# A change to a kernel

A Trainium2 kernel in Tile for eight cores. Each change is traced through the code before it is run; then its result is given, and at the end why.

## The inputs

From the reference program:

~~~python
D_MODEL = 1024
BATCH = 1
SEQ = 2048
DEPTH = 1
N_MIXERS = 3
EPS = 1e-6
CONV_WIDTH = 3
E_CONV = 2 * D_MODEL
HEAD_DIM = 64
ATT_HEADS = D_MODEL // HEAD_DIM
E_ATT = ATT_HEADS * HEAD_DIM
DILATION_PATTERNS = ((128, 1), (512, 4), (2048, 16))
N_DIL_GROUPS = len(DILATION_PATTERNS)
ATT_BLOCK = 128
REL_BUCKETS = 32
REL_MAX_DIST = 2048
NEG_INF = -1e30
E_SSM = D_MODEL
SSM_GROUP = 16
SSM_GROUPS = E_SSM // SSM_GROUP
SSM_STATE = 64
DT_MIN = 0.001
DT_MAX = 0.1
kernel_name = 'hybrid_conv_dilattn_s5_adaln_trunk'
_drawn_inputs = setup_float32
def setup_float32(seed: int = 0) -> dict:
    key = jax.random.key(0)
    ks = iter(jax.random.split(key, 64))
    def nrm(shape, scale):
        return jax.random.normal(next(ks), shape, jnp.float32) * scale
    D = D_MODEL
    inp = {}
    inp['x'] = nrm((BATCH, SEQ, D), 1.0)
    inp['c'] = nrm((BATCH, D), 1.0)
    inp['rel_bias'] = nrm((REL_BUCKETS, N_DIL_GROUPS * ATT_HEADS), 0.1)
    inp['final_g'] = 1.0 + nrm((D,), 0.01)
    def ada(prefix):
        inp[prefix + 'ada_w'] = nrm((D, 3 * D), 0.5 * D ** -0.5)
        inp[prefix + 'ada_b'] = nrm((3 * D,), 0.01)
    def conv_layer(prefix):
        ada(prefix)
        inp[prefix + 'w_in'] = nrm((D, 4 * E_CONV), D ** -0.5)
        inp[prefix + 'conv_w'] = nrm((CONV_WIDTH, E_CONV), CONV_WIDTH ** -0.5)
        inp[prefix + 'conv_b'] = nrm((E_CONV,), 0.01)
        inp[prefix + 'w_out'] = nrm((E_CONV, D), E_CONV ** -0.5)
    conv_layer('l0_')
    ada('l1_')
    inp['l1_w_in'] = nrm((D, (3 * N_DIL_GROUPS + 1) * E_ATT), D ** -0.5)
    inp['l1_w_out'] = nrm((E_ATT, D), E_ATT ** -0.5)
    ada('l2_')
    inp['l2_w_in'] = nrm((D, 2 * E_SSM), D ** -0.5)
    inp['l2_log_dt'] = jax.random.uniform(next(ks), (SSM_GROUPS,), jnp.float32, math.log(DT_MIN), math.log(DT_MAX))
    inp['l2_lambda_re'] = -0.5 + nrm((SSM_GROUPS, SSM_STATE), 0.01)
    inp['l2_lambda_im'] = math.pi * jnp.arange(SSM_STATE, dtype=jnp.float32)[None, :] + nrm((SSM_GROUPS, SSM_STATE), 0.01)
    inp['l2_b_re'] = nrm((SSM_GROUPS, SSM_STATE, SSM_GROUP), (2 * SSM_GROUP) ** -0.5)
    inp['l2_b_im'] = nrm((SSM_GROUPS, SSM_STATE, SSM_GROUP), (2 * SSM_GROUP) ** -0.5)
    inp['l2_c_re'] = nrm((SSM_GROUPS, SSM_GROUP, SSM_STATE), SSM_STATE ** -0.5)
    inp['l2_c_im'] = nrm((SSM_GROUPS, SSM_GROUP, SSM_STATE), SSM_STATE ** -0.5)
    inp['l2_d_skip'] = nrm((E_SSM,), 1.0)
    inp['l2_w_glu'] = nrm((E_SSM, E_SSM), E_SSM ** -0.5)
    inp['l2_b_glu'] = nrm((E_SSM,), 0.01)
    inp['l2_w_out'] = nrm((E_SSM, D), E_SSM ** -0.5)
    conv_layer('l3_')
    return inp
def setup_float32(seed=0):
    import zlib
    import numpy as np
    out = dict(_drawn_inputs(seed))
    spreads = {}
    factors = {'final_g': 35.599, 'l0_ada_b': 5.339, 'l0_conv_b': 26.422}
    for name, (base, spread) in spreads.items():
        noise = np.random.default_rng([zlib.crc32(name.encode()), seed]).standard_normal(out[name].shape)
        drawn = base * np.exp(spread * noise) if base else spread * noise
        out[name] = jnp.asarray(drawn.astype(out[name].dtype))
    for name, factor in factors.items():
        out[name] = (out[name] * factor).astype(out[name].dtype)
    return out
def setup_inputs():
    return {k: jnp.asarray(v).astype(jnp.bfloat16) for k, v in setup_float32(0).items()}
~~~

## The kernel

This version passes the check below.

~~~python
import numpy as np
import concourse.bass as bass
import concourse.tile as tile
from concourse import mybir
from concourse.libnrt import get_dma_mask_from_physical, logical_to_physical_core_id, PhysicalAddress
ACT = mybir.ActivationFunctionType
ALU = mybir.AluOpType
ENG = mybir.EngineType
BF = mybir.dt.bfloat16
F32 = mybir.dt.float32
GROUPS = [list(range(8))]
D, S, E = 1024, 2048, 2048
ROWS = S // 8
HALO = 2
KT = D // 128
ET = E // 128
EPS = 1e-6
CW = 256
NL = CW // 128
NARM = 512
EARLY_W = 2
SUBS = tuple((r, 32) for r in (32, 64, 96, 128, 160, 192, 0, 224))
WIDTHS = (128,) * 5 + (64, 64, 64)
def input_shard_spec():
    return {"l0_ada_w": (None, ("core_a", "core_b", "hbm")), "l0_ada_b": (("core_a", "core_b", "hbm"),)}
def kernel(tc, ins, outs):
    nc = tc.nc
    x, c, fg = ins["x"], ins["c"], ins["final_g"]
    ada_w, ada_b = ins["l0_ada_w"], ins["l0_ada_b"]
    w_in, conv_w, conv_b, w_out = ins["l0_w_in"], ins["l0_conv_w"], ins["l0_conv_b"], ins["l0_w_out"]
    xf = x[0]
    outf = outs[0][0]
    mask_d = nc.inline_tensor(np.repeat((np.arange(8) > 0).astype(np.float32)[:, None], 128, axis=1), "mask_c")
    def after(inst, *deps):
        for d in deps:
            tc.add_manual_dep(inst.ins, d.ins.name, mybir.DependencyInfo(mybir.DependencyClass.Sync, mybir.DependencyReason.DATA), reason="queue order")
    with (
        tc.tile_pool(name="const", bufs=1) as cp,
        tc.tile_pool(name="wts", bufs=4) as wp,
        tc.tile_pool(name="work", bufs=2) as kp,
        tc.tile_pool(name="psum", bufs=8, space=bass.MemoryType.PSUM) as pp,
    ):
        def ps():
            return pp.tile([128, 512], F32, name="ps", tag="ps")
        zero = cp.tile([128, 512], BF, name="zero")
        ones = cp.tile([1, 128], BF, name="ones")
        onec = cp.tile([128, 1], BF, name="onec")
        dum = cp.tile([1, 2], F32, name="dum")
        eps_t = cp.tile([128, 1], F32, name="eps_t")
        ident = cp.tile([128, 128], BF, name="ident")
        c_sb = cp.tile([8, 128], BF, name="c_sb")
        ada_sb = cp.tile([128, KT, 384], BF, name="ada_sb")
        adb_sb = cp.tile([128, 384], BF, name="adb_sb")
        x_sb = cp.tile([128, 2, D], BF, name="x_sb")
        mask = cp.tile([128, 1], F32, name="mask")
        rows_sb = cp.tile([64, 128], BF, name="rows_sb")
        wo = cp.tile([128, ET, D], BF, name="wo")
        g_q = {r: cp.tile([128, D * r // 128], BF, name=f"g_q{r}") for r in {r for _, r in SUBS}}
        sc = cp.tile([128, 8], BF, name="sc")
        mod3 = cp.tile([128, 3], BF, name="mod3")
        mine = cp.tile([3, 128], BF, name="mine")
        every = cp.tile([128, 8, 128], BF, name="every")
        ss = cp.tile([128, 2], F32, name="ss")
        sd = cp.tile([128, 2], F32, name="sd")
        rs = cp.tile([128, 2], F32, name="rs")
        junk = cp.tile([128, D], BF, name="junk")
        junk2 = cp.tile([128, D], BF, name="junk2")
        xn = cp.tile([128, 2, D], BF, name="xn")
        modc = cp.tile([128, 2, KT], F32, name="modc")
        hT = cp.tile([128, KT, ROWS], BF, name="hT")
        cv = cp.tile([128, 64], F32, name="cv")
        vlast = cp.tile([128, ET, HALO], F32, name="vlast")
        vall = cp.tile([128, 8, ET * HALO], F32, name="vall")
        vin = cp.tile([128, ET, HALO], F32, name="vin")
        vs = [cp.tile([128, HALO + ROWS], F32, name=f"v{i}") for i in range(2)]
        t2f = cp.tile([128, ET, HALO], BF, name="t2f")
        gzf = cp.tile([128, ET, HALO], BF, name="gzf")
        edge = [cp.tile([128, ET, HALO], F32, name=f"edge{i}") for i in range(2)]
        gate_bc = cp.tile([128, D], BF, name="gate_bc")
        yT = cp.tile([128, ET, ROWS], BF, name="yT")
        gats = [cp.tile([128, 8, D * r // 128], BF, name=f"gat{i}") for i, (_, r) in enumerate(SUBS)]
        xq = [cp.tile([128, D * r // 128], BF, name=f"xq{i}") for i, (_, r) in enumerate(SUBS[:-1])]
        mg = {r: cp.tile([128, r], F32, name=f"mg{r}") for r in {r for _, r in SUBS}}
        with tc.manual_schedule(engines={ENG.PE, ENG.Activation, ENG.DVE, ENG.Pool, ENG.SP}):
            nc.vector.memset(adb_sb[:], 0.0)
            nc.vector.memset(zero[:], 0.0)
            for v in vs:
                nc.gpsimd.memset(v[:, 0:HALO], 0.0)
            nc.vector.memset(onec[:], 1.0)
            nc.vector.memset(dum[:], 1.0)
            nc.vector.memset(ones[:], 1.0)
            nc.vector.memset(eps_t[:], EPS)
            nc.vector.memset(every[:], 0.0)
            nc.gpsimd.memset(ident[:], 1.0)
            nc.gpsimd.affine_select(out=ident[:], in_=ident[:], pattern=[[-1, 128]], compare_op=ALU.is_equal, fill=0.0, base=0, channel_multiplier=1)
            adv = ada_w.rearrange("(k p) n -> p k n", p=128)
            for h in range(2):
                nc.scalar.dma_start(out=ada_sb[:, 4 * h:4 * h + 4], in_=adv[:, 4 * h:4 * h + 4])
                if h == 0:
                    nc.scalar.dma_start(out=c_sb[:], in_=c[0].rearrange("(k p) -> k p", p=128))
            pid = nc.sync.partition_id()
            nc.scalar.dma_start(out=adb_sb[0:1, :], in_=ada_b.rearrange("(o n) -> o n", o=1))
            nc.sync.dma_start(out=mask[:], in_=mask_d[bass.ds(pid, 1), :].rearrange("o p -> p o"))
            nc.sync.dma_start(out=x_sb[:, 0, :], in_=xf[bass.ds(pid * ROWS, 128), :])
            nc.sync.dma_start(out=x_sb[:, 1, :], in_=xf[bass.ds(pid * ROWS + 128, 128), :])
            nc.scalar.activation(dum[:, 0:1], dum[:, 0:1], ACT.Silu)
            pw, pmod, pc, pm = (ps() for _ in range(4))
            def spin(n, w=256):
                for _ in range(n):
                    nc.tensor.matmul(pw[:, 0:w], lhsT=zero[:, 0:128], rhs=zero[:, 0:w], start=True, stop=True)
            wv = w_in.rearrange("(k p) (q e) -> p k q e", p=128, q=4)
            w_tiles = []
            late = []
            def load_chunk(j):
                wt = wp.tile([128, KT, 4, CW], BF, name="wt", tag="wt")
                sl = slice(j * CW, (j + 1) * CW)
                if j == 0:
                    for k in range(KT):
                        i = nc.sync.dma_start(out=wt[:, k], in_=wv[:, k, :, sl])
                        if k >= 1:
                            late.append(i)
                else:
                    for q in range(4):
                        nc.sync.dma_start(out=wt[:, :, q, :], in_=wv[:, :, q, sl])
                w_tiles.append(wt)
            load_chunk(0)
            nc.sync.dma_start(out=rows_sb[0:48, :], in_=conv_w.rearrange("t (e p) -> (t e) p", p=128))
            nc.sync.dma_start(out=rows_sb[48:64, :], in_=conv_b.rearrange("(e p) -> e p", p=128))
            load_chunk(1)
            pcb = pc[:].bitcast(BF)
            nc.tensor.transpose(pcb[:, 0:8], c_sb[:], ident[0:8, 0:8])
            nc.scalar.activation(sc[:], pcb[:, 0:8], ACT.Silu)
            nc.scalar.activation(dum[:, 1:2], dum[:, 0:1], ACT.Sqrt)
            nc.tensor.matmul(pmod[:, 8:16], lhsT=ones[0:1, :], rhs=ones[0:1, 0:8], start=True, stop=True)
            def modulation(k):
                for j in range(3):
                    js = slice(j * 128, (j + 1) * 128)
                    w, v = (ada_sb[:, k, js], sc[:, k:k + 1]) if k < KT else (adb_sb[:, js], onec[:])
                    nc.tensor.matmul(pm[:, j:j + 1], lhsT=w, rhs=v, start=(k == 0 and j == 0), stop=(k == KT), skip_group_check=j > 0)
            def sumsq(out_acc, src, scratch):
                nc.vector.scalar_tensor_tensor(scratch, src, 1.0, src, op0=ALU.mult, op1=ALU.mult, accum_out=out_acc)
            for k in range(KT + 1):
                modulation(k)
            spin(1, 384)
            pts = [ps(), ps()]
            def turned(t, k):
                bank = pts[t] if k >= EARLY_W else (pc, pm)[t]
                c0 = (k + 6 * (k < EARLY_W)) * 128
                return bank[:].bitcast(BF)[:, c0:c0 + 128]
            def transpose(t, ks):
                for k in ks:
                    nc.tensor.transpose(turned(t, k), xn[:, t, k * 128:(k + 1) * 128], ident[:])
            sb = cp.tile([128, 2], F32, name="sb")
            part = cp.tile([128, 2], F32, name="part")
            nd = (384, 256)
            def square_part(t):
                nc.scalar.activation(junk2[:, nd[t]:], x_sb[:, t, nd[t]:], ACT.Square, accum_out=ss[:, t:t + 1])
            def root(t):
                nc.vector.tensor_scalar(sb[:, t:t + 1], part[:, t:t + 1], 1.0 / D, EPS, op0=ALU.mult, op1=ALU.add)
                nc.scalar.activation(sd[:, t:t + 1], ss[:, t:t + 1], ACT.Sqrt, bias=sb[:, t:t + 1], scale=1.0 / D)
            square_part(0)
            nc.vector.tensor_copy(mod3[:], pm[:, 0:3])
            sumsq(part[:, 0:1], x_sb[:, 0, 0:nd[0]], junk[:, 0:nd[0]])
            pcm = pc[:].bitcast(BF)
            nc.tensor.transpose(pcm[0:3, 128:256], mod3[:], ident[:])
            trig = nc.vector.tensor_copy(mine[:], pcm[0:3, 128:256])
            root(0)
            square_part(1)
            spin(6)
            with tc.collective(replica_groups=GROUPS, shared_outs=[every[0:3]], sems=1) as cc:
                (recv,) = cc.sems
                inc = cc.remote_dma_broadcast_einops(every[0:3], mine[:], remote_sem=recv, repeat="R p n -> S p R n")
                cc.wait_inc(recv, inc, acquire=[every[0:3]])
            for i in late:
                after(i, trig)
            load_chunk(2)
            mod_d = nc.dram_tensor("mod_d", [1, 3 * D], BF)
            nc.sync.dma_start(out=mod_d[0].rearrange("(r p n) -> p r n", r=8, p=3), in_=every[0:3])
            load_chunk(3)
            nc.sync.dma_start(out=gate_bc[:], in_=mod_d[0:1, 2 * D:3 * D].broadcast_to([128, D]))
            for r in sorted({r for _, r in SUBS}):
                n, q = D * r // 128, 128 // r
                nc.sync.dma_start(out=g_q[r][:], in_=fg.rearrange("(q o n) -> q o n", q=q, o=1).broadcast_to([q, r, n]))
            wov = w_out.rearrange("(e p) d -> p e d", p=128)
            def load_wo(h):
                for e in (4 * h, 4 * h + 2):
                    nc.sync.dma_start(out=wo[:, e:e + 2, :], in_=wov[:, e:e + 2, :])
            for j in range(4, E // CW):
                if j in (4, 5, 7):
                    load_wo({4: 0, 5: 1, 7: 2}[j])
                load_chunk(j)
            load_wo(3)
            for i, (r0, r) in enumerate(SUBS[:-1]):
                q = 128 // r
                nc.sync.dma_start(out=xq[i][:], in_=xf[bass.ds(pid * ROWS + r0, r), :].rearrange("r (q n) -> q r n", q=q))
            sumsq(part[:, 1:2], x_sb[:, 1, 0:nd[1]], junk[:, 0:nd[1]])
            nc.vector.reciprocal(rs[:, 0:1], sd[:, 0:1])
            root(1)
            for h in range(2):
                hs = slice(h * 512, (h + 1) * 512)
                nc.vector.tensor_scalar(xn[:, 0, hs], x_sb[:, 0, hs], rs[:, 0:1], None, op0=ALU.mult)
            for r in range(8):
                nc.tensor.matmul(pmod[:, 3 * r:3 * r + 3], lhsT=every[:, r, :], rhs=ident[:, 0:3], start=False, stop=True, skip_group_check=True)
            transpose(0, range(KT))
            nc.vector.tensor_copy(modc[:].rearrange("p j k -> p (j k)"), pmod[:, 0:16])
            nc.vector.reciprocal(rs[:, 1:2], sd[:, 1:2])
            nc.vector.tensor_scalar(xn[:, 1, :], x_sb[:, 1, :], rs[:, 1:2], None, op0=ALU.mult)
            def modulate(t, k):
                dst = hT[:, k, t * 128:(t + 1) * 128]
                if k < 4 and (t == 1 or k >= EARLY_W):
                    nc.vector.tensor_scalar(dst, turned(t, k), modc[:, 1, k:k + 1], modc[:, 0, k:k + 1], op0=ALU.mult, op1=ALU.add)
                else:
                    nc.scalar.activation(dst, turned(t, k), ACT.Identity, bias=modc[:, 0, k:k + 1], scale=modc[:, 1, k:k + 1])
            for k in range(EARLY_W):
                modulate(0, k)
            def mm(dst, wt, k, q, l, start, stop, cols, **kw):
                nc.tensor.matmul(dst, lhsT=wt[:, k, q, l * 128:(l + 1) * 128], rhs=hT[:, k, cols], start=start, stop=stop, **kw)
            b0 = [ps() for _ in range(5)]
            jobs = [(b0[l], c0, q, l) for l in range(NL) for c0, q in ((0, 2), (ROWS, 3))]
            jobs += [(b0[2], 0, 0, 0), (b0[3], 0, 1, 0), (b0[4], 0, 0, 1)]
            def first_mm(jobs, k, lo, hi):
                for bank, c0, q, l in jobs:
                    first = k == 0 and lo == 0 and c0 == 0
                    mm(bank[:, c0 + lo:c0 + hi], w_tiles[0], k, q, l, first, first or k == KT - 1, slice(lo, hi), skip_group_check=not first)
            first_mm(jobs, 0, 0, 128)
            transpose(1, range(KT))
            for k in range(1, EARLY_W):
                first_mm(jobs, k, 0, 128)
            for k in range(EARLY_W):
                modulate(1, k)
            b0.append(ps())
            late_jobs = [(b0[5], 0, 1, 1)]
            for k in range(EARLY_W):
                first_mm(jobs, k, 128, ROWS)
                first_mm(late_jobs, k, 0, ROWS)
            for k in range(EARLY_W, KT):
                for t in range(2):
                    modulate(t, k)
            nc.scalar.activation(dum[:, 1:2], dum[:, 0:1], ACT.Silu)
            def finish(e, pu, pgc, pgz):
                gcs = kp.tile([128, ROWS], F32, name="gcs")
                nc.scalar.copy(gcs[:], pgc[:, 0:ROWS])
                v = vs[e % 2]
                nc.vector.tensor_tensor(v[:, HALO:], pu[:, 0:ROWS], gcs[:], op=ALU.mult)
                nc.gpsimd.tensor_copy(vlast[:, e, :], v[:, ROWS:])
                t0 = kp.tile([128, ROWS], F32, name="t0")
                nc.scalar.activation(t0[:], v[:, 0:ROWS], ACT.Identity, bias=cv[:, 48 + e:49 + e], scale=cv[:, e:e + 1])
                t1_ = kp.tile([128, ROWS], F32, name="t1_")
                nc.vector.scalar_tensor_tensor(t1_[:], v[:, 1:1 + ROWS], cv[:, 16 + e:17 + e], t0[:], op0=ALU.mult, op1=ALU.add)
                t2_ = kp.tile([128, ROWS], BF, name="t2_")
                nc.vector.scalar_tensor_tensor(t2_[:], v[:, 2:2 + ROWS], cv[:, 32 + e:33 + e], t1_[:], op0=ALU.mult, op1=ALU.add)
                sz = kp.tile([128, ROWS], F32, name="sz")
                nc.scalar.activation(sz[:], pgz[:, ROWS:2 * ROWS], ACT.Silu)
                gz = kp.tile([128, ROWS], BF, name="gz")
                nc.vector.tensor_tensor(gz[:], pgz[:, 0:ROWS], sz[:], op=ALU.mult)
                nc.vector.tensor_tensor(yT[:, e, :], gz[:], t2_[:], op=ALU.mult)
                return t2_, gz
            def keep_edge(e, t2_, gz):
                nc.gpsimd.tensor_copy(t2f[:, e, :], t2_[:, 0:HALO])
                nc.gpsimd.tensor_copy(gzf[:, e, :], gz[:, 0:HALO])
            def finish_edge(part):
                def tap(i, n):
                    return cv[:, i * ET:(i + 1) * ET].unsqueeze(2).broadcast_to([128, ET, n])
                e0, e1 = edge[0], edge[1][:, :, 0:1]
                if part == 0:
                    nc.vector.scalar_tensor_tensor(e0[:], vin[:], mask[:, 0:1], tap(0, HALO), op0=ALU.mult, op1=ALU.mult)
                    nc.vector.scalar_tensor_tensor(e1, vin[:, :, 1:2], mask[:, 0:1], tap(1, 1), op0=ALU.mult, op1=ALU.mult)
                    nc.vector.tensor_tensor(e0[:], e0[:], t2f[:], op=ALU.add)
                else:
                    nc.vector.tensor_tensor(e0[:, :, 0:1], e0[:, :, 0:1], e1, op=ALU.add)
                    nc.vector.tensor_tensor(yT[:, :, 0:HALO], e0[:], gzf[:], op=ALU.mult)
            def gate_wo(e0, e1):
                for e in range(e0, e1):
                    nc.vector.tensor_tensor(wo[:, e, :], wo[:, e, :], gate_bc[:], op=ALU.mult)
            gates = {6: (0, 1), 7: (1, 3), 8: (3, 5), 9: (5, 6), 10: (6, 8), 12: (8, 10), 13: (10, 12), 14: (12, 14), 15: (14, 16)}
            body = slice(0, ROWS)
            for j in range(E // CW):
                wt = w_tiles[j]
                if j == 0:
                    for k in range(EARLY_W, KT):
                        first_mm(jobs + late_jobs, k, 0, ROWS)
                    banks = [(b0[2], b0[3], b0[0]), (b0[4], b0[5], b0[1])]
                    cvp = ps()
                    cvb = cvp[:].bitcast(BF)
                    nc.tensor.transpose(cvb[:, 0:64], rows_sb[0:64, :], ident[0:64, 0:64])
                    nc.vector.tensor_copy(cv[:], cvb[:, 0:64])
                    for l in range(NL):
                        keep_edge(l, *finish(l, *banks[l]))
                else:
                    banks = [None] * NL
                    for q, l in ([(q, l) for q in range(4) for l in range(NL)] if j == 1 else [(q, l) for l in range(NL) for q in range(4)]):
                        if q == 0:
                            banks[l] = (ps(), ps(), ps())
                        dst = banks[l][0][:, 0:ROWS] if q == 0 else banks[l][1][:, 0:ROWS] if q == 1 else banks[l][2][:, (q - 2) * ROWS:(q - 1) * ROWS]
                        for k in range(KT):
                            mm(dst, wt, k, q, l, k == 0, k == KT - 1, body)
                        if q == 3:
                            e = j * NL + l
                            held = finish(e, *banks[l])
                            if e < ET - 1:
                                keep_edge(e, *held)
                            if e in gates:
                                gate_wo(*gates[e])
                if j == 2:
                    for r in sorted({r for _, r in SUBS}):
                        g = 128 // r
                        nc.gpsimd.tensor_copy(mg[r][:], ident[:, 0:r])
                        for b in range(1, g):
                            nc.gpsimd.tensor_tensor(mg[r][:], mg[r][:], ident[:, b * r:(b + 1) * r], op=ALU.add)
            nc.scalar.activation(dum[:, 1:2], dum[:, 0:1], ACT.Sqrt)
            with tc.collective(replica_groups=GROUPS, shared_outs=[vall[:]], sems=1) as cc:
                (recv,) = cc.sems
                inc = cc.remote_dma_broadcast_einops(vall[:], vlast[:].rearrange("p e h -> p (e h)"), remote_sem=recv, repeat="R p n -> S p R n")
                cc.wait_inc(recv, inc, acquire=[vall[:]])
            keep_edge(ET - 1, *held)
            nc.sync.dma_start(out=vin[:].rearrange("p e h -> p (e h)"), in_=vall[:, bass.ds((pid + 7) % 8, 1), :])
            SPLIT = 13
            def accumulate(i, po, lo, hi):
                r0, r = SUBS[i]
                t, c0 = r0 // 128, r0 % 128
                g, n = 128 // r, D * r // 128
                e0 = -1 if i == len(SUBS) - 1 else 0
                for e in range(e0 if lo == 0 else lo, hi):
                    for q in range(g):
                        lhsT = ident[:, c0:c0 + r] if e < 0 else yT[:, e, r0:r0 + r]
                        rhs = x_sb[:, t, q * n:(q + 1) * n] if e < 0 else wo[:, e, q * n:(q + 1) * n]
                        nc.tensor.matmul(po[q * r:(q + 1) * r, 0:n], lhsT=lhsT, rhs=rhs, start=(e == e0), stop=(e == ET - 1))
            def square(i, po):
                n = D * SUBS[i][1] // 128
                s0 = cp.tile([128, 1], F32, name=f"s0_{i}")
                xo = po[:, 0:n]
                if i < len(SUBS) - 1:
                    xs = cp.tile([128, n], F32, name=f"xs_{i}")
                    nc.vector.tensor_tensor(xs[:], xo, xq[i][:], op=ALU.add)
                    xo = xs[:]
                nc.scalar.activation(junk2[:, 0:n], xo, ACT.Square, accum_out=s0[:])
                if i < len(SUBS) - 2:
                    return s0, xs
                og = cp.tile([128, n], F32, name=f"og_{i}")
                nc.vector.tensor_tensor(og[:], xo, g_q[SUBS[i][1]][:], op=ALU.mult)
                return s0, og
            def scale(i, s0, og):
                r = SUBS[i][1]
                st = cp.tile([128, 1], F32, name=f"st_{i}")
                pq = ps()
                for q in range(128 // r):
                    nc.tensor.matmul(pq[q * r:(q + 1) * r, 0:1], lhsT=mg[r][:], rhs=s0[:, 0:1], start=True, stop=True)
                nc.scalar.activation(st[:], pq[:, 0:1], ACT.Sqrt, bias=eps_t[:], scale=1.0 / D)
                rstd = cp.tile([128, 1], F32, name=f"rstd_{i}")
                nc.vector.reciprocal(rstd[:], st[:])
                if i < len(SUBS) - 2:
                    nc.vector.scalar_tensor_tensor(gats[i][:, 0, :], og[:], rstd[:, 0:1], g_q[r][:], op0=ALU.mult, op1=ALU.mult)
                else:
                    nc.vector.tensor_scalar(gats[i][:, 0, :], og[:], rstd[:, 0:1], None, op0=ALU.mult)
            pos = [ps(), ps()]
            for i in range(2):
                accumulate(i, pos[i], 0, SPLIT)
            accumulate(0, pos[0], SPLIT, ET)
            held = square(0, pos[0])
            accumulate(1, pos[1], SPLIT, ET)
            pend = [(0, *held), (1, *square(1, pos[1]))]
            for i in range(2, len(SUBS)):
                po = ps()
                at = 0
                for stop in ((6, 11) if i == 2 else (10 if i < 5 else 9,)):
                    accumulate(i, po, at, stop)
                    if i in (3, 4):
                        finish_edge(i - 3)
                    scale(*pend.pop(0))
                    at = stop
                accumulate(i, po, at, ET)
                pend.append((i, *square(i, po)))
            scale(*pend.pop(0))
        outv = outf.rearrange("(k s) d -> s k d", s=ROWS)
        parts = [(i, lo, lo + w) for i in range(len(SUBS)) for w in (WIDTHS[i],) for lo in range(0, 128, w)]
        slots = [gats[i][lo:hi, 1:8, :] for i, lo, hi in parts]
        with tc.collective(replica_groups=GROUPS, shared_outs=slots, sems=len(parts)) as cc:
            for arm in tc.SwitchCoreId([ENG.Pool, ENG.SP], n=NARM):
                rank = arm.logical % 8
                phys = [logical_to_physical_core_id(arm.logical - rank + k, arm.node_id_4, trn_type="TRN2") for k in range(8)]
                if rank == 0:
                    inc = sum(bin(get_dma_mask_from_physical(p, phys[0])).count("1") for p in phys[1:])
                    cc.wait_entry_barrier(synchronizes=slots)
                    for sem, slot, (i, lo, hi) in zip(cc.sems, slots, parts):
                        r0, r = SUBS[i]
                        n = D * r // 128
                        cc.wait_inc(sem, inc, acquire=[slot])
                        for q in range(lo // r, hi // r):
                            nc.sync.dma_start(out=outv[r0:r0 + r, :, q * n:(q + 1) * n], in_=gats[i][q * r:(q + 1) * r])
                else:
                    pa = PhysicalAddress.from_phys(phys[0])
                    m = get_dma_mask_from_physical(phys[rank], phys[0])
                    for sem, (i, lo, hi) in zip(cc.sems, parts):
                        cc.remote_dma(gats[i][lo:hi, rank, :], gats[i][lo:hi, 0, :], remote_sem=sem, pid=pa.pnc, routing_id=pa.rid, dma_engine_mask=m)
~~~

## The check

Each version is built for the chip and then run in the instruction-level simulator with its race detector on. The run must end, and the outputs must be finite and agree with the reference within bounds. A version can fail by a data race, a semaphore race, a deadlock, NaN or inf, wrong values, a read of memory that it has not written, or a refusal by the build. The simulator fills memory that was never written with NaN and refuses most reads of bytes that still belong to an earlier tile. Tile gives a tile its slot at its first write; tiles of one tag take their slots in the order in which the code first writes them, while other ready work may be reordered; a deadlock over slots is found when the kernel is built. The race detector takes semaphore waits and drains, with what follows from them, as order. Queue order serves between TensorE's matmuls and transposes, except in the row-tile case below; on another engine it does not order a compute instruction's write after an earlier compute instruction's read, whatever the distance. It also counts as data races, when nothing orders them, two engines on one PSUM bank and 32-partition quadrant, reads included; two matmuls from different row tiles of one tiling mode into one bank and quadrant; and two Pool instructions in which different Q7 cores both read or both write the same 16 partitions, the cores being counted from each operand's start partition. A wait on an engine's compute instruction covers its earlier compute instructions. Most reads of SBUF or PSUM bytes last written under another tensor's name are refused, padding included.

## Change 1, to the kernel above

~~~diff
--- before.py
+++ after.py
@@ -19,6 +19,8 @@
 NL = CW // 128
 NARM = 512
 EARLY_W = 2
+FAST = (5, 7)
+WO_AT = (6, 7)
 SUBS = tuple((r, 32) for r in (32, 64, 96, 128, 160, 192, 0, 224))
 WIDTHS = (128,) * 5 + (64, 64, 64)
 def input_shard_spec():
@@ -80,6 +82,10 @@
         yT = cp.tile([128, ET, ROWS], BF, name="yT")
         gats = [cp.tile([128, 8, D * r // 128], BF, name=f"gat{i}") for i, (_, r) in enumerate(SUBS)]
         xq = [cp.tile([128, D * r // 128], BF, name=f"xq{i}") for i, (_, r) in enumerate(SUBS[:-1])]
+        hS = cp.tile([128, 4, 4, 128], BF, name="hS")
+        wT = cp.tile([128, 3, 4, 4, 128], BF, name="wT")
+        snap = cp.tile([128, 4, 512], F32, name="snap")
+        full = cp.tile([128, NL, 4, ROWS], F32, name="full")
         mg = {r: cp.tile([128, r], F32, name=f"mg{r}") for r in {r for _, r in SUBS}}
         with tc.manual_schedule(engines={ENG.PE, ENG.Activation, ENG.DVE, ENG.Pool, ENG.SP}):
             nc.vector.memset(adb_sb[:], 0.0)
@@ -186,10 +192,11 @@
                 for e in (4 * h, 4 * h + 2):
                     nc.sync.dma_start(out=wo[:, e:e + 2, :], in_=wov[:, e:e + 2, :])
             for j in range(4, E // CW):
-                if j in (4, 5, 7):
-                    load_wo({4: 0, 5: 1, 7: 2}[j])
+                if j in WO_AT:
+                    load_wo(WO_AT.index(j))
                 load_chunk(j)
-            load_wo(3)
+            for h in range(len(WO_AT), 4):
+                load_wo(h)
             for i, (r0, r) in enumerate(SUBS[:-1]):
                 q = 128 // r
                 nc.sync.dma_start(out=xq[i][:], in_=xf[bass.ds(pid * ROWS + r0, r), :].rearrange("r (q n) -> q r n", q=q))
@@ -238,10 +245,14 @@
                     modulate(t, k)
             nc.scalar.activation(dum[:, 1:2], dum[:, 0:1], ACT.Silu)
             def finish(e, pu, pgc, pgz):
-                gcs = kp.tile([128, ROWS], F32, name="gcs")
-                nc.scalar.copy(gcs[:], pgc[:, 0:ROWS])
+                if pgc is None:
+                    pu, gc, pgz = pu[:, 0], pu[:, 1], pu[:, 2:4].rearrange("p q r -> p (q r)")
+                else:
+                    gcs = kp.tile([128, ROWS], F32, name="gcs")
+                    nc.scalar.copy(gcs[:], pgc[:, 0:ROWS])
+                    gc = gcs[:]
                 v = vs[e % 2]
-                nc.vector.tensor_tensor(v[:, HALO:], pu[:, 0:ROWS], gcs[:], op=ALU.mult)
+                nc.vector.tensor_tensor(v[:, HALO:], pu[:, 0:ROWS], gc, op=ALU.mult)
                 nc.gpsimd.tensor_copy(vlast[:, e, :], v[:, ROWS:])
                 t0 = kp.tile([128, ROWS], F32, name="t0")
                 nc.scalar.activation(t0[:], v[:, 0:ROWS], ACT.Identity, bias=cv[:, 48 + e:49 + e], scale=cv[:, e:e + 1])
@@ -255,6 +266,61 @@
                 nc.vector.tensor_tensor(gz[:], pgz[:, 0:ROWS], sz[:], op=ALU.mult)
                 nc.vector.tensor_tensor(yT[:, e, :], gz[:], t2_[:], op=ALU.mult)
                 return t2_, gz
+            def prepare_rows():
+                lo, hi = hT[:, 0:4], hT[:, 4:8]
+                a11, a12, a21, a22 = lo[:, :, 0:128], hi[:, :, 0:128], lo[:, :, 128:256], hi[:, :, 128:256]
+                nc.gpsimd.tensor_tensor(hS[:, 0], a21, a22, op=ALU.add)
+                nc.gpsimd.tensor_tensor(hS[:, 1], hS[:, 0], a11, op=ALU.subtract)
+                nc.gpsimd.tensor_tensor(hS[:, 2], a11, a21, op=ALU.subtract)
+                nc.gpsimd.tensor_tensor(hS[:, 3], a12, hS[:, 1], op=ALU.subtract)
+            def blocks(wt):
+                return [wt[:, 4 * i:4 * i + 4, :, l * 128:(l + 1) * 128] for i in range(2) for l in range(2)]
+            def prepare_columns(j):
+                b11, b12, b21, b22 = blocks(w_tiles[j])
+                t1, t2, t4 = (wT[:, i] for i in range(3))
+                steps = []
+                for k in range(4):
+                    steps.append((nc.vector, t1[:, k], b12[:, k], b11[:, k]))
+                    steps.append((nc.gpsimd, t2[:, k], b22[:, k], t1[:, k]))
+                    steps.append((nc.vector, b12[:, k], b22[:, k], b12[:, k]))
+                    steps.append((nc.gpsimd, t4[:, k], b21[:, k], t2[:, k]))
+                return steps
+            def run(steps, n):
+                for eng, out, a, b in steps[:n]:
+                    eng.tensor_tensor(out, a, b, op=ALU.subtract)
+                del steps[:n]
+            def fast_chunk(j, wt):
+                b11, t3, b21, b22 = blocks(wt)
+                t1, t2, t4 = (wT[:, i] for i in range(3))
+                a11, a12, a22 = hT[:, 0:4, 0:128], hT[:, 4:8, 0:128], hT[:, 4:8, 128:256]
+                px, py, pz = ps(), ps(), ps()
+                s1, s6, s67, s5 = (snap[:, i] for i in range(4))
+                def product(bank, w, h, first):
+                    for q in range(4):
+                        for k in range(4):
+                            start = first and q == 0 and k == 0
+                            nc.tensor.matmul(bank[:, q * 128:(q + 1) * 128], lhsT=w[:, k, q], rhs=h[:, k], start=start, stop=start or k == 3, skip_group_check=not start)
+                def put(l, half):
+                    return full[:, l, :, half * 128:(half + 1) * 128]
+                def quad(ap):
+                    return ap.rearrange("p (q r) -> p q r", q=4)
+                product(px, b11, a11, True)
+                nc.scalar.copy(s1, px[:])
+                product(py, t2, hS[:, 1], True)
+                nc.scalar.copy(s6, py[:])
+                product(pz, t1, hS[:, 0], True)
+                nc.scalar.copy(s5, pz[:])
+                product(px, b21, a12, False)
+                nc.scalar.copy(put(0, 0), quad(px[:]))
+                product(py, t3, hS[:, 2], False)
+                nc.scalar.copy(s67, py[:])
+                nc.vector.tensor_tensor(s6, s6, s1, op=ALU.add)
+                product(pz, b22, hS[:, 3], False)
+                nc.vector.tensor_tensor(put(1, 0), quad(pz[:]), quad(s6), op=ALU.add)
+                nc.vector.tensor_tensor(s67, s67, s1, op=ALU.add)
+                nc.vector.tensor_tensor(put(1, 1), quad(s67), quad(s5), op=ALU.add)
+                product(py, t4, a22, False)
+                nc.vector.tensor_tensor(put(0, 1), quad(py[:]), quad(s1), op=ALU.add)
             def keep_edge(e, t2_, gz):
                 nc.gpsimd.tensor_copy(t2f[:, e, :], t2_[:, 0:HALO])
                 nc.gpsimd.tensor_copy(gzf[:, e, :], gz[:, 0:HALO])
@@ -272,8 +338,9 @@
             def gate_wo(e0, e1):
                 for e in range(e0, e1):
                     nc.vector.tensor_tensor(wo[:, e, :], wo[:, e, :], gate_bc[:], op=ALU.mult)
-            gates = {6: (0, 1), 7: (1, 3), 8: (3, 5), 9: (5, 6), 10: (6, 8), 12: (8, 10), 13: (10, 12), 14: (12, 14), 15: (14, 16)}
+            gates = {10: (0, 2), 11: (2, 4), 12: (4, 7), 13: (7, 10), 14: (10, 13), 15: (13, 16)}
             body = slice(0, ROWS)
+            steps = []
             for j in range(E // CW):
                 wt = w_tiles[j]
                 if j == 0:
@@ -286,6 +353,20 @@
                     nc.vector.tensor_copy(cv[:], cvb[:, 0:64])
                     for l in range(NL):
                         keep_edge(l, *finish(l, *banks[l]))
+                    prepare_rows()
+                elif j in FAST:
+                    run(steps, len(steps))
+                    fast_chunk(j, wt)
+                    for l in range(NL):
+                        e = j * NL + l
+                        held = finish(e, full[:, l], None, None)
+                        if e < ET - 1:
+                            keep_edge(e, *held)
+                        if e in gates:
+                            gate_wo(*gates[e])
+                        if j + 1 in FAST:
+                            steps = steps or prepare_columns(j + 1)
+                            run(steps, 8)
                 else:
                     banks = [None] * NL
                     for q, l in ([(q, l) for q in range(4) for l in range(NL)] if j == 1 else [(q, l) for l in range(NL) for q in range(4)]):
@@ -301,6 +382,9 @@
                                 keep_edge(e, *held)
                             if e in gates:
                                 gate_wo(*gates[e])
+                            if j + 1 in FAST:
+                                steps = steps or prepare_columns(j + 1)
+                                run(steps, 8)
                 if j == 2:
                     for r in sorted({r for _, r in SUBS}):
                         g = 128 // r
~~~

### Trace

1. Hunks in order.
- Constants `FAST = (5, 7)` and `WO_AT = (6, 7)`.
- New const-pool tiles: `hS` [128,4,4,128] BF, `wT` [128,3,4,4,128] BF, `snap` [128,4,512] F32, `full` [128,NL,4,ROWS] F32.
- SP order of `load_wo`: pieces 0 and 1 before chunks 6 and 7, pieces 2 and 3 after the last chunk.
- `finish` accepts `pgc is None` and then reads `full` in SBUF.
- New helpers: `prepare_rows`, `blocks`, `prepare_columns`, `run`, `fast_chunk` (three PSUM banks of tag `ps`).
- `gates` rewritten for e = 10..15; `steps = []`.
- Loop: `prepare_rows()` after j=0, a branch for j=5 and 7, and `run(steps, 8)` in j=4 and 6.

2. The algebra: does `fast_chunk` compute A·B? With A split by rows and K halves, `hS` holds S1=a21+a22, S2=S1-a11, S3=a11-a21, S4=a12-S2. `blocks` yields, for i then l, b11, b12, b21, b22. The steps give t1=b12-b11, t2=b22-t1, t3=b22-b12 (written over b12) and t4=b21-t2.
- C11: `px` holds a11·b11 + a12·b21, put at (0,0). Correct.
- C12: `pz` = S1·t1 + S4·b22, plus `s6` = S2·t2 + P1, put at (1,0). Correct.
- C22: `s67` = P6+P7, then +P1, then +`s5` (S1·t1), put at (1,1). Correct.
- C21: needs U3 - a22·(t2-b21). Since t4 carries the opposite sign, the add in `product(py, t4, a22, False)` followed by +`s1` is right, put at (0,1).

`put(l, half)` indexes column block then row half, which is what `full[:, l]` delivers to `finish`.

3. In-place column work: is b12 overwritten before t1 has read it? For each k the list is t1, t2, t3, t4, and t1[k] precedes the b12[k] write on DVE. Tile tracks the WAR and the Pool-to-DVE reads of t1 and t2. At j=4, l=0: `steps` is empty, so 16 entries are made and 8 run; l=1 runs the other 8. At j=5, `run(steps, 0)` does nothing. At j=6 the same is done for chunk 7, and `wT` is rewritten only after chunk 5's matmuls, again a tracked WAR. Every entry has three operands of shape [128,4,128] in SBUF, all starting at partition 0, so quadrants and Q7 cores agree.

4. PSUM flags. `start` is true only for q=0, k=0 of the first product of a bank. Per the Trainium skill's PSUM page, that clears the written bits of the whole 2 KiB bank, so q=1..3 overwrite at their first k and add afterwards. The second product, with `first` False, adds onto set bits; nothing else clears them, since ScalarE and VectorE accesses do not alter them. Each bank belongs to one tile, and Tile serializes same-bank accesses across engines, so `nc.scalar.copy(s6, py[:])` comes before the next product into `py`. Each DVE add reads at most one PSUM input. No fault here.

5. Could the SP order deadlock? `load_wo(0)` stands after `load_chunk(5)`, which needs chunk 1's slot of four. Gates at e=10 need wo 0..1, issued before chunk 6, which waits only for chunk 2. Gates at e=12 need wo 4..6, issued before chunk 7, which waits for chunk 3. Pieces 2 and 3 follow chunk 7. Each wait points to an earlier chunk. Gate ranges 0-2, 2-4, 4-7, 7-10, 10-13, 13-16 cover all sixteen once, and e=10, 11, 14, 15 are visited in the fast branch.

6. `finish` with SBUF operands: `pu[:, 2:4]` flattened gives 512 columns, q=2 in 0:256 and q=3 in 256:512, matching `pgz[:, 0:ROWS]` and `pgz[:, ROWS:2 * ROWS]`. `full` is written in all four quarters before use.

7. Numbers: t2, S4 and t4 are bf16 sums of a few terms, so a few extra bf16 roundings on two of eight chunks. The result should stay finite; the bound itself is not printed.

8. Space: growth is 4096 (`hS`) + 12288 (`wT`) + 8192 (`snap`) + 8192 (`full`) = 32768 bytes per partition. That is large, so the whole is added up.
- `zero` 1024, `ones` 256, `ident` 256, `c_sb` 256, `ada_sb` 6144, `adb_sb` 768, `x_sb` 4096, `rows_sb` 256, `wo` 32768, `g_q` 512: 46336.
- `mine` 256, `every` 2048, `junk` and `junk2` 4096, `xn` 4096, `modc` 64, `hT` 4096, `cv` 256, `vlast` 128, `vall` 1024, `vin` 128, `vs` 2064, `t2f` and `gzf` 128, `edge` 256, `gate_bc` 2048, `yT` 8192: 28880, running 75216.
- `gats`: 8 × (8·256·2) = 32768, running 107984. `xq` 7 × 512 = 3584 and `mg` 128: 111696.
- `xs_0`..`xs_6`: 7 × 1024; `og_6`, `og_7`: 2 × 1024. Running 120912.
- Pool `wts`: 4 × 16384 = 65536, running 186448.
- Pool `work`, two of each of `gcs`, `t0`, `t1_`, `sz` at 1024 and `t2_`, `gz` at 512: 10240, running 196688.

Before the change that is about 192.1 KiB before small tiles and padding.

9. Against the limit: the Trainium skill's SBUF page gives 224 KiB active per partition and about 208 KiB (212992 bytes) usable after the descriptor scratch. After the change the sum is 196688 + 32768 = 229456. That exceeds 212992 by 16464 bytes. It even exceeds the 229376 bytes of the whole active partition by 80, before `onec`, `dum`, `eps_t`, `mask`, `ss`, `sd`, `rs` and the `s0_`, `st_`, `rstd_` tiles are counted.

10. Could slots be shared? Here, without `offset=`, only tiles of one tag share slots. Every const tile has its own name, including those in lists, with bufs=1, and no pool closes before the others open. No tile was dropped or shrunk by the diff. Early-dead tiles such as `ada_sb` or `xn` keep their own tag, so their bytes do not serve `wT`. How the builder might reuse a dead const tag is not printed, and that is the only way out.

11. Weighing: algebra, flags, gates and SP order all close. The arithmetic of the pools does not fit, and that is met while the kernel is built, before any schedule or value matters. The forecast is a refusal by the build for lack of SBUF space. Should it fit after all, the riskiest new access is the in-place write of b12, closed by the step order of t1 before t3.

Verdict before the run: the build refuses it (chance of passing: 22 in 100).

### Result

The version was refused by the build.

~~~text
ValueError: Not enough space for pool "wts" with 64 kb per partition, max_allocated=0 in MemoryType.SB. There was 56.625 kb per partition left
Pool allocated at kernel.py:50
~~~

## Trying a fix

Steps 8 and 9 found this fault. `const` leaves 56.625 KiB where `wts` wants 64, and step 8's 10240-byte `work` must still follow. The whole shortage is 75776 - 57984 = 17792 bytes. A repair must overlay dead bytes, which step 10 did not consider.

~~~diff
--- before.py
+++ after.py
@@ -66,5 +66,4 @@
         sd = cp.tile([128, 2], F32, name="sd")
         rs = cp.tile([128, 2], F32, name="rs")
-        junk = cp.tile([128, D], BF, name="junk")
         junk2 = cp.tile([128, D], BF, name="junk2")
         xn = cp.tile([128, 2, D], BF, name="xn")
@@ -82,6 +81,6 @@
         yT = cp.tile([128, ET, ROWS], BF, name="yT")
         gats = [cp.tile([128, 8, D * r // 128], BF, name=f"gat{i}") for i, (_, r) in enumerate(SUBS)]
-        xq = [cp.tile([128, D * r // 128], BF, name=f"xq{i}") for i, (_, r) in enumerate(SUBS[:-1])]
-        hS = cp.tile([128, 4, 4, 128], BF, name="hS")
+        xq = [ada_sb[:].rearrange("p k n -> p (k n)")[:, i * 256:(i + 1) * 256] for i in range(len(SUBS) - 1)]
+        hS = xn[:].rearrange("p t (a k r) -> p (t a) k r", a=2, k=4)
         wT = cp.tile([128, 3, 4, 4, 128], BF, name="wT")
         snap = cp.tile([128, 4, 512], F32, name="snap")
@@ -167,5 +166,5 @@
             square_part(0)
             nc.vector.tensor_copy(mod3[:], pm[:, 0:3])
-            sumsq(part[:, 0:1], x_sb[:, 0, 0:nd[0]], junk[:, 0:nd[0]])
+            sumsq(part[:, 0:1], x_sb[:, 0, 0:nd[0]], xn[:, 0, 0:nd[0]])
             pcm = pc[:].bitcast(BF)
             nc.tensor.transpose(pcm[0:3, 128:256], mod3[:], ident[:])
@@ -201,5 +200,5 @@
                 q = 128 // r
                 nc.sync.dma_start(out=xq[i][:], in_=xf[bass.ds(pid * ROWS + r0, r), :].rearrange("r (q n) -> q r n", q=q))
-            sumsq(part[:, 1:2], x_sb[:, 1, 0:nd[1]], junk[:, 0:nd[1]])
+            sumsq(part[:, 1:2], x_sb[:, 1, 0:nd[1]], xn[:, 1, 0:nd[1]])
             nc.vector.reciprocal(rs[:, 0:1], sd[:, 0:1])
             root(1)
@@ -415,5 +414,5 @@
                 xo = po[:, 0:n]
                 if i < len(SUBS) - 1:
-                    xs = cp.tile([128, n], F32, name=f"xs_{i}")
+                    xs = full[:, i // 4, i % 4, 0:n]
                     nc.vector.tensor_tensor(xs[:], xo, xq[i][:], op=ALU.add)
                     xo = xs[:]
@@ -421,5 +420,5 @@
                 if i < len(SUBS) - 2:
                     return s0, xs
-                og = cp.tile([128, n], F32, name=f"og_{i}")
+                og = snap[:, i - len(SUBS) + 2, 0:n]
                 nc.vector.tensor_tensor(og[:], xo, g_q[SUBS[i][1]][:], op=ALU.mult)
                 return s0, og
~~~

Dropping `junk` frees 2048 bytes, `xq` in `ada_sb` 3584, `hS` in `xn` 4096, and `xs` and `og` in `full` and `snap` 9216: 18944 in all, 1152 above the shortage. Each view is written only after the older data's last reader, which Tile tracks. The slack is thin, slicing a view with `[:]` is a small risk, and the bf16 rounding of the two fast chunks, hidden so far, is the larger one. Chance of passing: 72 in 100.

The patched version passed the check.

The pass confirms that the pools fit and that the chunks' values stay within the bound; the patched version was not run on a chip. The patch cures the fault for the check and keeps the whole change. `square_part` could also write to `xn`. "must overlay dead bytes" is too strong, since smaller buffers could also do. Step 10 did weigh dead tiles, only not views.

## Why change 1 failed

The rule is the Trainium skill's SBUF figure of about 208 KiB usable per partition, which all open pools share. In `const`, with `bufs=1` and a name of its own for every tile, each new tile adds its full size. Before the change the same sum left room for `wts` and `work`; no tile had to borrow bytes.

On a chip. The build refuses this version, so no program exists and nothing reaches a chip.

The trace in hindsight. The forecast was right, and steps 8 and 9 decided it. Recounted, 46336 + 28880, 111696, 120912 and 196688 hold, as do the growth of 32768 and the excess of 16464 bytes over 212992. One phrase in step 3 is false, without bearing on the outcome: it speaks of Pool-to-DVE reads of t1 and t2, but t1 is written on DVE and read on Pool, and t2 is both written and read on Pool.

The message settles the doubt left open in step 10: early-dead const tiles such as `ada_sb` and `xn` gave no bytes back to new names. It also shows where the shortage is met, at pool `wts`, before `work` is placed. The pass of the patched version shows that the algebra, written bits, gates and load order of steps 2 to 6 hold under the simulator, and that the extra bf16 roundings left open in step 7 stay within the bound.

To carry over. When a change adds SBUF tiles, add up every open pool in bytes per partition, slots included, against the usable 208 KiB. Within an open pool whose tiles take no `offset=`, a tile that is no longer read does not by itself give its space to a tile of another tag; a shared tag or, as here, a view of it can put new data there.
